# A change to a kernel

A Trainium2 kernel in Tile. Each change is traced through the code before it is run; then its result is given, and at the end why.

## The inputs

From the reference program:

~~~python
D_MODEL = 1024
BATCH = 1
SEQ = 256
DEPTH = 2
N_EVEN = (DEPTH + 1) // 2
N_ODD = DEPTH // 2
GROUP_WIDTH = D_MODEL // 2
RET_HEADS = 4
RET_HEAD_DIM = GROUP_WIDTH // RET_HEADS
RET_W = RET_HEADS * RET_HEAD_DIM
RET_THETA = 10000.0
DIFF_HEADS = 4
DIFF_HEAD_DIM = GROUP_WIDTH // (2 * DIFF_HEADS)
DIFF_V_DIM = 2 * DIFF_HEAD_DIM
DIFF_QK_W = 2 * DIFF_HEADS * DIFF_HEAD_DIM
DIFF_V_W = DIFF_HEADS * DIFF_V_DIM
ROPE_THETA = 500000.0
DIFF_ROT_DIM = DIFF_HEAD_DIM // 4
MLA_HEADS = 4
MLA_Q_RANK = 256
MLA_KV_RANK = 128
MLA_NOPE = 64
MLA_ROPE = 32
MLA_V = GROUP_WIDTH // MLA_HEADS
GLA_HEADS = 4
GLA_K_DIM = GROUP_WIDTH // 2 // GLA_HEADS
GLA_V_DIM = GROUP_WIDTH // GLA_HEADS
GLA_K_W = GLA_HEADS * GLA_K_DIM
GLA_V_W = GLA_HEADS * GLA_V_DIM
GLA_GATE_RANK = 16
GLA_TAU = 16.0
CHUNK = 64
Q_BLOCK = 128
N_GROUPS = 4
EXPERTS_PER_GROUP = 8
N_EXPERTS = N_GROUPS * EXPERTS_PER_GROUP
TOP_K_IN_GROUP = 2
D_EXPERT = 512
MOE_BLOCK = 128
ALPHA = (2.0 * DEPTH) ** 0.25
def setup_inputs(seed=0):
    out = dict(first_inputs(seed))
    for name, value in second_inputs(seed + 1).items():
        if name != "x":
            out[name + "_2"] = value
    return out
def setup_inputs(seed=0):
    import zlib
    import numpy as np
    out = dict(_drawn_inputs(seed))
    spreads = {}
    factors = {'ev_lk1': 6.237,
     'ev_lq2': 6.317,
     'ev_lk2': 2.933,
     'ev_subln': 8.0,
     'od_q_norm': 8.0,
     'od_w_uq': 3.669,
     'od_kv_norm': 8.0,
     'od_gla_w2_f': 4.565,
     'od_gla_w2_b': 4.024,
     'od_gla_norm': 8.0,
     'moe_b_grp': 8.0,
     'moe_b_exp': 8.0,
     'pool_scale_2': 8.0,
     'hgrn_norm_g_2': 8.0}
    for name, (base, spread) in spreads.items():
        noise = np.random.default_rng([zlib.crc32(name.encode()), seed]).standard_normal(out[name].shape)
        drawn = base * np.exp(spread * noise) if base else spread * noise
        out[name] = __import__('jax').numpy.asarray(drawn.astype(out[name].dtype))
    for name, factor in factors.items():
        out[name] = (out[name] * factor).astype(out[name].dtype)
    return out
~~~

## The kernel

This version passes the check below. Parts that the changes do not touch are left out, as marked.

~~~python
import math
from contextlib import ExitStack, contextmanager
import numpy as np
import concourse.bass as bass
import concourse.tile as tile
from concourse import mybir
F32 = mybir.dt.float32
F32R = mybir.dt.float32r
I32 = mybir.dt.int32
U32 = mybir.dt.uint32
AF = mybir.ActivationFunctionType
ALU = mybir.AluOpType
# ... lines 13 to 15 left out
P = 128
# ... lines 17 to 26 left out
QUARTERS = [(0, 0), (0, 1), (1, 0), (1, 1)]
HALVES = [(0, 0), (1, 0), (0, 1), (1, 1)]
class Net:
    def __init__(self, tc, es, A, ring=6):
        self.tc, self.nc, self.A = tc, tc.nc, A
        nc = self.nc
        pool = lambda name, bufs, **k: es.enter_context(tc.tile_pool(name=name, bufs=bufs, **k))
# ... lines 34 to 39 left out
        self.acc = pool("acc", 1, space=PSUM)
# ... lines 41 to 45 left out
        self.turn, self.slots = 0, []
# ... lines 47 to 70 left out
    def phase(self, slots=""):
        with ExitStack() as es:
            pool = lambda name, bufs: es.enter_context(self.tc.tile_pool(name=self.nm(name), bufs=bufs, reuse_waits="tile"))
# ... lines 74 to 81 left out
        self.turn, self.slots = 0, []
    def nm(self, s):
        self.n += 1
        return f"{s}_{self.n}"
    def load(self, src):
        slots = self.slots or [(self.ring, "w")]
# ... lines 88 to 97 left out
        elif tag[0] == "m":
            t = pool.tile([P, 2048], F32, tag=tag, name=self.nm("w"), bufs=1)
        else:
            t = pool.tile([P, KC, T], F32R, tag=tag, name=self.nm("w"), bufs=3)
# ... lines 102 to 117 left out
    def exp_ln(self, t):
        nc = self.nc
        a = nc.scalar.activation(t, t, AF.Exp, scale=-1.0)
        self.tc.add_manual_dep(a.ins, self.tables.ins.name, NO_SYNC, reason="tables")
        nc.scalar.activation(t, t, AF.Ln, bias=1.0)
    def split(self, src, n=2048, late=False):
# ... lines 124 to 126 left out
        def part(eng, a, b):
            c = slice(a, b)
            r.append(eng.tensor_tensor(lo[:, c], src[:, c], hi[:, c].bitcast(F32), ALU.subtract))
# ... lines 130 to 170 left out
    def new_xT(self):
        self.x2 = self.sb.tile([P, KC, 2, T], F32R, tag="x2", name=self.nm("x2"), bufs=1)
# ... lines 173 to 179 left out
    def put_T(self, src, blk, k0, xT):
# ... lines 181 to 185 left out
        self.fence(nc.scalar.copy(dh, pt), nc.vector.tensor_tensor(dl, pt, dh.bitcast(F32), ALU.subtract))
# ... lines 187 to 191 left out
    def load_offset(self, i):
# ... lines 193 to 196 left out
        self.nc.gpsimd.tensor_tensor(two[32:40], raw[32:40], two[32:40].bitcast(F32), ALU.subtract)
    def turned(self, out, src, j):
        self.nc.tensor.matmul(out, src, self.ident, is_transpose=True, start=j == 0, stop=False, skip_group_check=True)
    def residual(self, acc, xf, pieces=QUARTERS):
# ... lines 201 to 203 left out
    def keep_busy(self, bank, n, any=None):
        bank = bank.rearrange("p a b -> p (a b)") if len(bank.shape) == 3 else bank
        for _ in range(n):
            self.nc.tensor.matmul(bank, self.zero, self.any if any is None else any, start=True, stop=True)
    def new_xf(self):
        return self.sb.tile([P, 4, P], F32, tag="xf", name=self.nm("xf"), bufs=4)
    def norm(self, acc, ln, parts, out=None, plan=None, order=QUARTERS, first=None, idle=0):
        nc, sm = self.nc, self.sm
        V, S, G = nc.vector, nc.scalar, nc.gpsimd
# ... lines 213 to 224 left out
        def gained(blk, h):
            V.scalar_tensor_tensor(z[blk][:, h], acc[blk][h], mv[blk][:, 0:1], gain[h], ALU.subtract, ALU.mult)
        def scaled(blk, h):
            S.activation(z[blk][:, h], z[blk][:, h], AF.Copy, scale=rs[blk])
        def last(blk, h):
            V.scalar_tensor_tensor(z[blk][:, h], z[blk][:, h], rs[blk], offset[:, h], ALU.mult, ALU.add)
            (S if h else nc.sync).dma_start(out[blk * P:(blk + 1) * P, h * 512:(h + 1) * 512], z[blk][:, h])
        def busy(blk, h, n):
            pts[blk, h] = self.bank([4, P])
            self.keep_busy(pts[blk, h], n)
        def turn(blk, h):
            if (blk, h) not in pts:
                pts[blk, h] = self.bank([4, P])
            for j in range(4):
                self.turned(pts[blk, h][:, j], z[blk][:, h, j * P:(j + 1) * P], j)
            nc.tensor.matmul(pts[blk, h], offset, self.pick[:, 4 * h:4 * h + 4].unsqueeze(2).to_broadcast([P, 4, P]),
                             start=False, stop=True, skip_group_check=True)
        def whole(blk, h, eng=S):
            xf[blk][h] = self.new_xf()
            return eng.copy(xf[blk][h], pts[blk, h]) if eng is S else V.tensor_copy(xf[blk][h], pts[blk, h])
        def hi(blk, h):
            S.copy(xT[0][:, 4 * h:4 * h + 4, blk * P:(blk + 1) * P], pts[blk, h])
        def lo(blk, h):
            dh, dl = (x[:, 4 * h:4 * h + 4, blk * P:(blk + 1) * P] for x in xT)
            return V.tensor_tensor(dl, pts[blk, h], dh.bitcast(F32), ALU.subtract)
# ... lines 250 to 321 left out
    def ffn(self, pre, ln_i, out=None):
        with self.phase():
# ... lines 324 to 336 left out
            def do_down(c, hh, hl, pieces):
# ... lines 338 to 340 left out
                for blk, h in pieces:
                    s = slice((c % 2) * D + h * 512, (c % 2) * D + h * 512 + 512)
                    bs = slice(blk * P, (blk + 1) * P)
                    self.mm3(acc[blk][h], (hh[:, bs], hl[:, bs]), (dh[:, s], dl[:, s]), False, c == NFC - 1, skip_group_check=True)
# ... lines 345 to 347 left out
            def summed(h, bank):
                nc.vector.tensor_reduce(h, bank.rearrange("p i t -> p t i"), AX.X, ALU.add)
            def parted(h):
                hh = self.pb.tile([P, T], F32R, tag="hh", name=self.nm("hh"), bufs=KEPT)
                hl = self.pb.tile([P, T], F32R, tag="hl", name=self.nm("hl"), bufs=KEPT)
                two = nc.scalar.copy(hh, h), nc.vector.tensor_tensor(hl, h, hh.bitcast(F32), ALU.subtract)
# ... lines 354 to 359 left out
            for blk in range(2):
                bs = slice(blk * P, (blk + 1) * P)
# ... lines 362 to 364 left out
            for c in range(1, NFC):
# ... lines 366 to 369 left out
                for g, t in enumerate((sl, h)):
                    ps = self.ps.tile([P, 2, T], F32, tag="ps", name=self.nm("gu"))
                    for k in range(KC):
                        s = slice((g * KC + k) * P, (g * KC + k + 1) * P)
                        nc.tensor.matmul(ps, wh[:, s], x2[:, k], start=k == 0, stop=False, skip_group_check=True)
                        nc.tensor.matmul(ps[:, 0], wl[:, s], xh[:, k], start=False, stop=k == KC - 1, skip_group_check=True)
# ... lines 376 to 378 left out
                    if c == 1 and g == 0:
                        pt = self.bank([T])
# ... lines 381 to 402 left out
    def router_weights(self, wr, br):
        nc = self.nc
        w = self.ep.tile([P, KC * 40], F32, tag="wr", name=self.nm("wr"), bufs=1)
        nc.sync.dma_start(w, wr)
        bb = self.ep.tile([P, 40], F32, tag="br", name=self.nm("br"), bufs=1)
        nc.sync.dma_start(bb, br.to_broadcast([P, 40]))
        return w, bb
    def router(self, w):
# ... lines 411 to 413 left out
        L, M, R, G = tile([40], "L"), tile([32], "M", F32R), tile([32], "R"), tile([32], "G")
        cnt = sm.tile([1, 32], F32, tag="r_cnt", name=self.nm("cnt"))
        b = {}
        def logits(xf, blk, h):
            if blk == h == 0:
                bank = self.acc.tile([P, 512], F32, tag="a00", name=self.nm("pl"))
                b["pl"] = bank[:, 0:80].rearrange("p (b e) -> p b e", b=2)
                b["pr"] = bank[:, 80:176].rearrange("p (b e) -> p b e", b=3)
# ... lines 422 to 430 left out
        def choose():
            nc.vector.tensor_tensor(L, b["pl"], bb.unsqueeze(1).to_broadcast([P, 2, 40]), ALU.add)
            b["gm"], gi = top(L[:, :, 0:8], "g")
            V = tile([32], "V")
# ... lines 435 to 455 left out
        def odds():
            gm, em = b["gm"], b["em"]
            d, ge = b["d"], b["ge"] = tile([1], "d"), tile([4], "ge")
            nc.vector.tensor_tensor(ge, L[:, :, 0:4], gm[:, :, 0:1].to_broadcast([P, 2, 4]), ALU.subtract)
            nc.vector.tensor_tensor(d, em[:, :, 1:2], em[:, :, 0:1], ALU.subtract)
            nc.scalar.activation(ge, ge, AF.Exp)
            nc.scalar.activation(d, d, AF.Exp)
        def gates():
            d, ge, oh = b["d"], b["ge"], b["oh"]
            gs, s1, w1 = tile([1], "gs"), tile([1], "s1"), tile([1], "w1")
            nc.vector.tensor_reduce(gs, ge, AX.X, ALU.add)
            nc.vector.tensor_scalar(s1, d, 1.0, ALPHA, ALU.add, ALU.mult)
            nc.vector.tensor_tensor(s1, s1, gs, ALU.mult)
# ... lines 469 to 474 left out
        def more():
            nb = sm.tile([1, 33], F32, tag="r_nb", name=self.nm("nb"))
            nc.vector.tensor_scalar(nb[:, 0:32], cnt, 64.5, None, ALU.is_gt)
            for c in (128.5, 192.5):
                nc.vector.scalar_tensor_tensor(nb[:, 0:32], cnt, c, nb[:, 0:32], ALU.is_gt, ALU.add)
            nc.vector.tensor_reduce(nb[:, 32:33], nb[:, 0:32], AX.X, ALU.add)
            nbi = sm.tile([1, 33], I32, tag="r_nbi", name=self.nm("nbi"))
            nc.vector.tensor_copy(nbi, nb)
            return nbi
        return logits, choose, rank, ranked, count, odds, gates, more
    def turn_x(self, xf, blk, h):
        pt = self.bank([512])
        for j in range(4):
            self.nc.tensor.transpose(pt[:, j * P:(j + 1) * P], xf[blk][h][:, j], self.ident)
        return pt.rearrange("p (q k) -> p k q", k=KC)
    def gather_mm(self, pg, S, xr, q, start, stop):
        per = pg.shape[1]
        for j in range(per):
            for i, v in enumerate(xr):
                for b in range(2):
                    self.nc.tensor.matmul(pg[:, j], v[:, b, q * per + j], S[:, b], start=start and j + i + b == 0,
                                          stop=stop and i == len(xr) - 1 and b == 1, skip_group_check=True)
    def gather_out(self, pg, xg, q):
        per = pg.shape[1]
        dst = xg[:, q * per:(q + 1) * per]
        if q % 2:
            self.nc.vector.tensor_copy(dst, pg)
        else:
            self.nc.scalar.copy(dst, pg)
    def gather(self, S, n, xr, xg, q, s=0):
        pg = self.bank([512 // n, n])
        self.gather_mm(pg, S, xr, q, True, True)
        self.gather_out(pg[:, :, s:], xg[:, :, s:], q)
    def slot_map(self, S, gcol, h=None):
        nc = self.nc
        n = gcol.shape[-1]
        pt = self.ps.tile([P, 2 * P + n], F32, tag="ps", name=self.nm("pst"))
        for b in range(2):
            nc.tensor.transpose(pt[:, b * P:(b + 1) * P], S[:, b], self.ident)
        for b in range(2):
            nc.tensor.matmul(pt[:, 2 * P:2 * P + n], S[:, b], gcol[:, b], start=b == 0, stop=b == 1)
        maps = []
        for i in range(n):
            ST = self.pb.tile([P, 2, P], F32R, tag="ST", name=self.nm("ST"), bufs=3)
            gs = self.pb.tile([P, 1], F32, tag="gs", name=self.nm("gs"), bufs=3)
            for o in range(n):
                src, dst = (slice(64 * k, 64 * k + 64) if n == 2 else slice(0, P) for k in (i, o))
                for c in (nc.vector.tensor_copy(ST[dst], pt[src, 0:2 * P].rearrange("p (b t) -> p b t", b=2)),
                          nc.vector.tensor_copy(gs[dst], pt[src, 2 * P + i:2 * P + i + 1])):
                    if h is not None:
                        self.tc.add_manual_dep(c.ins, h.ins.name, NO_SYNC, reason="h first")
            maps.append((ST, gs))
        return maps
    def expert_in(self, pu, i, xg, ws):
        for half, w in enumerate(ws):
            for k in range(4):
                for j in range(2):
                    self.nc.tensor.matmul(pu[64 * j:64 * j + 64, i], xg[:, 4 * half + k], w[k][:, 256 * j:256 * j + 256],
                                          start=half + k == 0, stop=half == 1 and k == 3)
    def expert_act(self, pu):
# ... lines 535 to 541 stand in the diff
        ph = self.ps.tile([P, 2, P], F32, tag="ps", name=self.nm("ph"))
        for c in range(2):
            nc.tensor.transpose(ph[:, c], h.rearrange("p (f c) -> p c f", c=2)[:, c], self.ident)
# ... lines 545 to 551 stand in the diff
            for c in range(2):
# ... lines 553 to 563 stand in the diff
            y = self.pb.tile([P, 512], F32R, tag=f"y{jj}", name=self.nm("y"), bufs=1)
            nc.scalar.activation(y[r], py[r], AF.Copy, scale=gs[r])
            nc.vector.scalar_tensor_tensor(y[o], py[r], gs[r], y[r].bitcast(F32), ALU.mult, ALU.subtract)
            ys.append(y)
        return ys
    def combine(self, acc, ST, ys, which=QUARTERS):
# ... lines 570 to 579 stand in the diff
        n = len(tiles)
        for i, t in enumerate(tiles):
            m = 4 // n
            v = src.rearrange("p k (j f) -> p (k j) f", f=512)[:, m * i:m * i + m]
            self.nc.sync.dma_start(t.rearrange("p (q f) -> p q f", f=512), v)
        return [t[:, 512 * q:512 * q + 512] for t in tiles for q in range(4 // n)]
    def expert_stream(self, wg, wu, wd):
        vg = wg.rearrange("e (p k) f -> e p k f", p=P)
        vu = wu.rearrange("e (p k) f -> e p k f", p=P)
        vd = wd.rearrange("e (j p c) n -> e j p c n", j=2, p=P)
        return vg, vu, vd, [src for e in range(wg.shape[0]) for src in
                            (vg[e, :, 0:4], vg[e, :, 4:8], vu[e, :, 0:4], vu[e, :, 4:8], vd[e, 0], vd[e, 1])]
    def parted_tiles(self, tag):
        if tag == "h":
            return [self.wk.tile([P, 2048], F32R, tag="wh", name=self.nm("w")).bitcast(F32)]
        if tag == "n":
            return [self.sb.tile([P, 2, 512], F32, tag="n", name=self.nm("w")).rearrange("p a b -> p (a b)") for _ in range(2)]
        return [self.new_xf().rearrange("p a b -> p (a b)") for _ in range(4)]
    def load_early(self, tiles, router, *w):
        if not self.early:
            self.routes = self.router_weights(*router)
        for c in tiles:
            t = [self.shared_tile()] if c == "e" else self.x_halves()
            for t in t:
                self.early.append(self.load_tiles(self.expert_stream(*w)[3][1 + len(self.early)], [t]))
    def share_tile(self, n):
        self.lasting = ExitStack()
        self.ep = self.lasting.enter_context(self.tc.tile_pool(name=self.nm("ep"), bufs=n, reuse_waits="tile"))
    def free_tile(self):
        if self.ep:
            self.lasting.close()
            self.ep = None
    def shared_tile(self):
        return self.ep.tile([P, 2048], F32, tag="e", name=self.nm("e"))
    def moe(self, slots, pre, *a):
        with self.phase(slots):
            f = self._moe(pre, *a)
        self.free_tile()
        return f
    def _moe(self, pre, wg, wu, wd, ln_i):
        nc, tc = self.nc, self.tc
        E = wg.shape[0]
        vg, vu, vd, stream = self.expert_stream(wg, wu, wd)
        loaded, self.early = self.early, []
        self.turn = len(loaded)
        first = stream[0]
        del stream[:1 + self.turn]
        def fetch(n):
            for _ in range(min(n, len(stream))):
                if len(stream) <= 6 * (E - 9):
                    self.turn += next(i for i in range(len(self.slots)) if self.slots[(self.turn + i) % len(self.slots)][0])
                pool, tag = self.slots[self.turn % len(self.slots)]
                if pool:
                    loaded.append(self.quarters(self.load(stream.pop(0))))
                else:
                    self.turn += 1
                    loaded.append(self.load_tiles(stream.pop(0), self.parted_tiles(tag)))
        w = self.routes
        fetch(len(self.slots) - 3 - self.turn)
        def one_hot(e0, R):
            S = self.pb.tile([P, 2, 4, 64], F32R, tag="S", name=self.nm("S"))
            for b in range(2):
                nc.vector.tensor_tensor(S[:, b], self.iota1.unsqueeze(1).to_broadcast([P, 4, 64]),
                                        R[:, b, e0:e0 + 4].unsqueeze(2).to_broadcast([P, 4, 64]), ALU.is_equal)
            return S
# ... lines 645 to 647 left out
        flat = lambda S: S.rearrange("p b e s -> p b (e s)")
        logits, choose, rank, ranked, count, odds, gates, more = self.router(w)
        xr = [self.wk.tile([P, 2, KC, P], F32R, tag="wl", name=self.nm("xr")) for _ in range(2)]
        AC, V = nc.scalar, nc.vector
        b0 = {}
        def plan(xf, turn, whole):
# ... lines 654 to 656 left out
                    x0.append(self.sb.tile([P, 2, 512], F32, tag="n", name=self.nm("x0")).rearrange("p a b -> p (a b)").rearrange("p (k f) -> p k f", k=KC))
                AC.copy(half(x0[blk], h), pt[blk, h])
            def hi(blk):
                AC.copy(xr[0][:, blk], x0[blk])
            def lo(blk):
                V.tensor_tensor(xr[1][:, blk], x0[blk], xr[0][:, blk].bitcast(F32), ALU.subtract)
            pt, x0 = {}, []
            for h in range(2):
                whole(0, h)
                logits(xf, 0, h)
                turn(1, h)
            whole(1, 0)
            whole(1, 1, V)
            pt[0, 0] = self.turn_x(xf, 0, 0)
            logits(xf, 1, 0)
            logits(xf, 1, 1)
            raw(0, 0)
            for q in QUARTERS[1:]:
                pt[q] = self.turn_x(xf, *q)
                raw(*q)
            hi(0)
            choose()
            acc = b0["acc"] = self.accs()
            self.residual(acc, xf, QUARTERS[1:3])
            R = b0["R"] = rank()
            odds()
            hi(1)
            ranked()
            S0 = self.pb.tile([P, 2, 64], F32, tag="sl", name=self.nm("S0"), bufs=1)
            V.tensor_tensor(S0, self.iota1.unsqueeze(1).to_broadcast([P, 2, 64]), R[:, :, 0:1].to_broadcast([P, 2, 64]), ALU.is_equal)
            self.residual(acc, xf, QUARTERS[3:])
            count()
            xg = b0["xg"] = xg_tile()
            for g in range(2):
                pg = self.bank([4, 64])
                for k in range(4):
                    for b in range(2):
                        nc.tensor.matmul(pg[:, k], x0[b][:, 4 * g + k], S0[:, b], start=k + b == 0, stop=b == 1, skip_group_check=True)
                (V.tensor_copy if g else AC.copy)(xg[:, 4 * g:4 * g + 4, 0:64], pg)
            self.residual(acc, xf, QUARTERS[:1])
            b0["S"] = one_hot(0, R)
            b0["G"] = gates()
            for blk in range(2):
                lo(blk)
            b0["nbi"] = more()
        def overflow():
            total = nc.values_load(nbi[0:1, 32:33], min_val=0, max_val=96)
            with tc.If(total > 0):
                ov = [self.sb.tile([P, 2, 512], F32, tag="n", name=self.nm("ov")) for _ in range(2)]
                for t in ov:
                    nc.vector.memset(t, 0.0)
                ow = self.wk.tile([P, 2048], F32R, tag="wh", name=self.nm("ow")).bitcast(F32)
                with tc.For_i(0, E, 1) as e:
                    n_e = nc.values_load(nbi[0:1, bass.ds(e, 1)], min_val=0, max_val=3)
                    with tc.For_i(0, n_e, 1) as b:
                        rb = self.pb.tile([P, 2], F32, tag="orb", name=self.nm("orb"))
                        bv = self.pb.tile([P, 1], F32, tag="obv", name=self.nm("obv"))
                        gc = self.pb.tile([P, 2, 1], F32, tag="ogc", name=self.nm("ogc"))
                        nc.vector.tensor_copy(rb, R[:, :, bass.ds(e, 1)])
                        nc.vector.tensor_copy(gc, G[:, :, bass.ds(e, 1)])
# ... lines 717 to 723 stand in the diff
                        self.gather(oS[:, :, 0], 64, xr, ox, 0)
                        (ST, gs), = self.slot_map(flat(oS).bitcast(F32), gc)
                        def again(v, k):
                            for i in range(2):
                                src = v[bass.ds(e, 1), :, 4 * i:4 * i + 4] if k == 4 else v[bass.ds(e, 1), i]
                                nc.scalar.dma_start(ow.rearrange("p (k f) -> p k f", k=k), src.rearrange("o p k f -> (o p) k f"))
                                yield self.quarters(ow)
                        pu = self.bank([2, 256])
                        for i, v in enumerate((vg, vu)):
                            self.expert_in(pu, i, ox, again(v, 4))
                        hT = self.expert_turn(self.expert_act(pu)[0])
                        y = self.expert_down(hT, again(vd, 2), gs)
                        for i in range(2):
                            for j in range(2):
                                po = self.bank([512])
                                nc.tensor.matmul(po, ST[:, i], y[j], start=True, stop=True)
                                nc.vector.tensor_tensor(ov[i][:, j], ov[i][:, j], po, ALU.add)
                for i in range(2):
                    for j in range(2):
                        nc.tensor.matmul(acc[i][j], self.ident, ov[i][:, j], start=False, stop=False, skip_group_check=True)
        pre(plan=plan)
        self.load_offset(ln_i)
        loaded.insert(0, self.load_tiles(first, self.parted_tiles("h")))
        fetch(3)
        acc, R, S, xg, G, nbi = (b0[k] for k in ("acc", "R", "S", "xg", "G", "nbi"))
        nxt, pend = None, None
        for e in range(E):
            fetch(6 - len(loaded))
            ws = [loaded.pop(0) for _ in range(6)]
            if e == E - 1:
                self.slots = []
                self.prepare(True)
                ln = self.load_gain(ln_i)
            i = e % 4
            if i == 0 and nxt:
# ... lines 759 to 772 stand in the diff
                    maps = self.slot_map(flat(S[:, :, i:i + 2]).bitcast(F32), G[:, :, e:e + 2], last)
                ST, gs = maps[i % 2]
                ahead, then = [], []
                if nxt:
                    ahead.append(lambda: self.gather(flat(nxt[0]), 256, xr, nxt[1], i))
                if pend:
                    add = [lambda q=q: self.combine(acc, *pend, [q]) for q in QUARTERS]
                    n = 1 if nxt else 2
                    ahead += add[:n]
                    then += add[n:]
                if e == 0:
                    three = [lambda q=q: self.gather(flat(S), 256, xr, xg, q, 64) for q in range(4)]
                    ahead, then, end = three[:1], three[1:2], three[2:] + ahead
                for f in ahead:
                    f()
# ... lines 788 to 794 stand in the diff
        return lambda **k: self.norm(acc, ln, [lambda b=b: self.combine_last(acc, *pend, b) for b in range(2)], idle=12, **k)
    def pair(self):
        self.pairs = 1 - self.pairs
        return [self.acc.tile([P, 512], F32, tag=f"a{self.pairs}{h}", name=self.nm("pr")) for h in range(2)]
    def granule_tok(self, x, k0, outs, first, last, blks=(0, 1), w=None, **k):
        n = outs[0].shape[-1]
        wh, wl = w or self.take()
        for blk in blks:
            bs = slice(blk * P, (blk + 1) * P)
            for j in range(4):
                s = slice(j * n, (j + 1) * n)
                self.mm3(outs[blk], (x[0][:, k0 + j, bs], x[1][:, k0 + j, bs]), (wh[:, s], wl[:, s]),
                         first and j == 0, last and j == 3, **k)
    def granule_feat(self, x, k0, outs, first, last):
        wh, wl = self.take()
        for c in range(4):
            for j in range(4):
                s = slice(j * 512 + c * P, j * 512 + c * P + P)
                self.mm3(outs[c // 2][:, c % 2], (wh[:, s], wl[:, s]), (x[0][:, k0 + j], x[1][:, k0 + j]),
                         first and j == 0 and c % 2 == 0, last and j == 3, skip_group_check=True)
    def first_slab(self, pre, n=512, whole=False):
        self.pairs = 1
        o = [t[:, :n] for t in self.pair()]
        def first(x, blk, h, i, end, ks=range(4)):
            for k in () if h else ks:
                w = self.ready[k // 4][i % 2]
                j = k % 4 * n
                self.nc.tensor.matmul(o[blk], x[i // 2][:, k, blk * P:(blk + 1) * P], w[:, j:j + n], start=i == k == 0, stop=end and k == KC - 1)
        xf, x = pre(first=first)
        for _ in range(1 + whole):
            self.take()
        return xf, x, o
    def rest_slab(self, x, o):
        self.granule_tok(x, 4, o, False, True)
    def slab(self, x, between=(), n=512, feat=False):
        o = [t[:, :n] for t in self.pair()]
        if feat:
            o = [t.rearrange("p (c t) -> p c t", c=2) for t in o]
        f = self.granule_feat if feat else self.granule_tok
        f(x, 0, o, True, False)
        for g in between:
            g()
        f(x, 4, o, False, True)
        return o
    def out_proj(self, mT, ks, acc, ends=None, late=True, both=False):
        skip = dict(skip_group_check=True)
        o = lambda h: [acc[0][h], acc[1][h]]
        if both:
            v = self.take()
            zero = lambda b: self.granule_tok(mT, 4 * ks, o(0), False, not ends, (b,), v, **skip)
        else:
            self.granule_tok(mT, 4 * ks, o(0), False, not ends, **skip)
        w = self.take(late and not ends)
        one = lambda b: self.granule_tok(mT, 4 * ks, o(1), False, not ends, (b,), w, **skip)
        if not ends and both:
            return [lambda b=b: (zero(b), one(b)) for b in range(2)]
        if not ends:
            return [lambda b=b: one(b) for b in range(2)]
        for b in range(2):
            one(b), ends(b)
    def bank(self, shape):
        return self.ps.tile([P] + shape, F32, tag="ps", name=self.nm("ps"))
    def evac(self, dst, src, i, scale=1.0):
        if i % 2:
            return self.nc.vector.tensor_scalar(dst, src, float(scale), None, ALU.mult)
        return self.nc.scalar.activation(dst, src, AF.Copy, scale=float(scale))
# ... lines 861 to 868 left out
    def mean_square_scale(self, z, heads, width, eps, center):
# ... lines 870 to 872 left out
        for blk in range(2):
            for h in range(heads):
                st = sm.tile([P, 6], F32, tag="mss", name=self.nm("mss"), bufs=4)
# ... lines 876 to 883 left out
    def softmax_parts(self, s, scale):
# ... lines 885 to 887 left out
        e = self.pb.tile([P, 2, T], F32, tag="sme", name=self.nm("sme"), bufs=4)
        nc.vector.tensor_reduce(m, s, AX.X, ALU.max)
        nc.vector.tensor_scalar(m, m, -float(scale), None, ALU.mult)
        for b in range(2):
            nc.scalar.activation(e[:, b], s[:, b], AF.Exp, bias=m[:, b:b + 1], scale=float(scale), accum_out=l[:, b:b + 1])
# ... lines 893 to 895 left out
    def transpose_p(self, p):
        nc = self.nc
        pt = self.bank([2, T])
# ... lines 899 to 904 left out
    def rope_tok(self, z, cs, heads, half, eng=None):
        eng = eng or self.nc.gpsimd
        t = self.pb.tile([P, 4, heads, half], F32, tag="rope", name=self.nm("rope"), bufs=1)
        for b in range(2):
# ... lines 909 to 911 left out
            t = self.pb.tile([P, 4, heads, half], F32, tag="rope", name=self.nm("rope"), bufs=1)
            for i, (u, v) in enumerate(((x1, c), (x2, s), (x2, c), (x1, s))):
                eng.tensor_tensor(t[:, i], u, v, ALU.mult)
            eng.tensor_tensor(x1, t[:, 0], t[:, 1], ALU.subtract)
# ... lines 916 to 920 left out
    def _mixer0(self, pre, ln_i, early=lambda t: None):
        nc, A = self.nc, self.A
        pb, p1 = self.pb, self.p1
# ... lines 924 to 943 left out
        def decays(last):
# ... lines 945 to 947 left out
            for h in range(4):
                t = pb.tile([P, 2, T], F32, tag="sme", name=self.nm("dtmp"), bufs=4)
# ... lines 950 to 956 left out
        def lam():
# ... lines 958 to 960 left out
            nc.gpsimd.tensor_tensor(nlam, ls[:, 1:2], ls[:, 0:1], ALU.subtract)
# ... lines 962 to 969 left out
        def turn(z, zT):
            for h2 in range(2):
                pt = self.bank([2, T])
# ... lines 973 to 979 left out
        def scores(h):
            e, r = [], []
            for i in range(2):
                rows = slice(64 * i, 64 * i + 64)
                s = self.bank([2, T])
# ... lines 985 to 990 left out
            for b in range(2):
                nc.scalar.activation(e[0][:, b], e[0][:, b], AF.Copy, scale=r[0][:, b:b + 1])
# ... lines 993 to 996 left out
        def values(p, v, o, h):
            if not o:
                o[0] = pb.tile([P, 2, 512], F32, tag="dqk", name=self.nm("o"))
            po = self.bank([2, P])
# ... lines 1001 to 1012 left out
        def rotary(i, o2):
            cb = rot[:, 0].unsqueeze(1).to_broadcast([P, 2, T])
            sb = rot[:, 1].unsqueeze(1).to_broadcast([P, 2, T])
            for c2 in range(2):
                z = qk[:, i, 2 * c2:2 * c2 + 2]
                zs = o2[c2]
                zz = pb.tile([P, 2, T], F32, tag="sme", name=self.nm("zz"), bufs=4)
# ... lines 1020 to 1023 left out
        def ret_scores(h):
            st = self.bank([2, T])
            for sb in range(2):
                nc.tensor.matmul(st[:, sb], kT[:, h, sb * P:(sb + 1) * P], qT[:, h], start=True, stop=True)
            rT[h] = pb.tile([P, 2, T], F32, tag="sme", name=self.nm("rpT"), bufs=4)
            nc.vector.scalar_tensor_tensor(rT[h], st, float(RET_SCALE), decay[h], ALU.mult, ALU.mult)
        def ret_norm():
            o = ro[0]
            mean, rs = self.mean_square_scale([o[:, 0], o[:, 1]], 4, P, EPS_LN, True)
            for b in range(2):
                for h in range(4):
                    sl = o[:, b, h * P:(h + 1) * P]
                    nc.vector.tensor_scalar(sl, sl, mean[:, 4 * b + h:4 * b + h + 1], rs[:, 4 * b + h:4 * b + h + 1], ALU.subtract, ALU.mult)
# ... lines 1037 to 1061 left out
        acc = self.accs()
# ... lines 1063 to 1076 left out
    def decay_sums(self, g, cum, rev):
        out = []
        for b in range(2):
            ps = self.bank([3, P])
# ... lines 1081 to 1084 left out
    def decay_factors(self, g, cum, qT, kT, rev, scale, most, lim):
        nc, pb = self.nc, self.pb
        sums = self.decay_sums(g, cum, rev)
        mid = pb.tile([P, T], F32, tag="mid", name=self.nm("mid"))
        e = pb.tile([P, 4, T], F32, tag="dfe", name=self.nm("dfe"), bufs=1)
        for b in range(2):
            bs = slice(b * P, (b + 1) * P)
# ... lines 1092 to 1094 left out
            for j in range(2):
                nc.scalar.activation(e[:, order[j], bs], m23[:, j], AF.Exp, scale=float(scale))
        nc.scalar.activation(e[:, 0], mid, AF.Exp, scale=float(scale))
        nc.scalar.activation(e[:, 1], mid, AF.Exp, scale=-float(scale))
# ... lines 1099 to 1108 left out
    def decay_scores(self, f, heads, rev):
        banks = [self.bank([2, T]) for _ in heads]
        q, k, x2, x3 = range(4)
        for F in banks:
            self.nc.tensor.matmul(F.rearrange("p a (c t) -> p (a c) t", t=P), self.zero, self.any, start=True, stop=False, skip_group_check=True)
        def piece(part, sb, lhs, s, rhs, t):
            for rows, F in zip(heads, banks):
                self.nc.tensor.matmul(F[part, sb, t], f[rows, lhs, s], f[rows, rhs, t], start=False, stop=False, skip_group_check=True)
        for b in range(2):
            for c in range(2):
                o = 128 * b + 64 * c
                far = slice(o, o + 64)
                for h in range(2):
                    s = slice(o + 32 * h, o + 32 * h + 32)
                    near = slice(o, o + 32) if rev else slice(o + 32, o + 64)
                    piece(slice(64 * c + 32 * h, 64 * c + 32 * h + 32), b, k, s, q, far if (h == 1) == rev else near)
            h0, h1 = slice(128 * b, 128 * b + 64), slice(128 * b + 64, 128 * b + 128)
            s, t = (h1, h0) if rev else (h0, h1)
            piece(slice(64, 128) if rev else slice(0, 64), b, x2, s, x2, t)
        b0, b1 = slice(0, 128), slice(128, 256)
        s, t = (b1, b0) if rev else (b0, b1)
        piece(slice(0, 128), 1 if rev else 0, x3, s, x3, t)
# ... lines 1131 to 1142 left out
    def decay_exact(self, n, g, cum, qT, kT, rev, scale, heads):
        nc, tc, pb = self.nc, self.tc, self.pb
        sums = self.decay_sums(g, cum, rev)
        C = pb.tile([P, T], F32, tag="dxc", name=self.nm("dxc"), bufs=1)
# ... lines 1147 to 1149 left out
        for _ in heads:
            SF.append(pb.tile([P, 2, T], F32, tag="sme", name=self.nm("sf"), bufs=4))
            nc.vector.memset(SF[-1], 0.0)
        blocks = lambda z: z.rearrange("p (n i) -> p n i", i=64)
        with tc.For_i(0, n, 1) as j:
# ... lines 1155 to 1160 left out
            w = pb.tile([P, T], F32, tag="dxw", name=self.nm("dxw"), bufs=1)
            nc.vector.tensor_tensor(blocks(w), blocks(C), cj.to_broadcast([P, 4, 64]), ALU.subtract)
            nc.vector.tensor_scalar(w, w, 0.0, None, ALU.min)
            nc.scalar.activation(w, w, AF.Exp, scale=float(scale))
            nc.vector.tensor_tensor(w, w, qT, ALU.mult)
            nc.vector.tensor_tensor(blocks(w), blocks(w), kj.to_broadcast([P, 4, 64]), ALU.mult)
            for (rows, _), sf in zip(heads, SF):
                ps = self.bank([T])
                nc.tensor.matmul(ps, self.ones[rows], w[rows], start=True, stop=True)
                for b in range(2):
                    for c in range(2):
                        s = slice(128 * b + 64 * c, 128 * b + 64 * c + 64)
                        nc.vector.scalar_tensor_tensor(sf[:, b, s], ps[:, s], oh[:, c:c + 1], sf[:, b, s], ALU.mult, ALU.add)
        mask = pb.tile([P, 2, T], F32, tag="sme", name=self.nm("maskx"), bufs=4)
        nc.vector.memset(mask, 0.0)
        for b in range(2):
            for c in range(2):
                p = slice(64 * c, 64 * c + 64)
                t = slice(128 * b + 64 * c, 128 * b + 64 * c + 64)
# ... lines 1180 to 1189 left out
    def _mixer1(self, pre, ln_i, early=lambda t: None):
        nc, A = self.nc, self.A
        pb, p1 = self.pb, self.p1
# ... lines 1193 to 1223 left out
        def gates():
# ... lines 1225 to 1228 left out
            for b in range(2):
                pz = self.bank([512])
# ... lines 1231 to 1234 left out
        def latents():
            _, rq = self.mean_square_scale([c[:, b, 0:256] for b in range(2)], 1, 256, EPS_RMS, False)
            _, rk = self.mean_square_scale([c[:, b, 256:384] for b in range(2)], 1, 128, EPS_RMS, False)
            for b in range(2):
                for (s, r, w) in ((slice(0, 256), rq, qn), (slice(256, 384), rk, kvn)):
                    nc.vector.scalar_tensor_tensor(c[:, b, s], c[:, b, s], r[:, b:b + 1], w, ALU.mult, ALU.mult)
            self.rope_tok(kr, cs16, 1, 16)
        def turn_latents():
            for b in range(2):
                pt = self.bank([3, P])
# ... lines 1245 to 1247 left out
        def expand(b):
            bs = slice(b * P, (b + 1) * P)
            pq = self.bank([4, 96])
# ... lines 1251 to 1253 left out
            for h2 in range(2):
                pk = self.bank([2, 192])
# ... lines 1256 to 1259 left out
        def turn(i, z):
            for h2 in range(2):
                pt = self.bank([2, T])
# ... lines 1263 to 1267 left out
        def scores(h):
            s = self.bank([2, T])
# ... lines 1270 to 1272 left out
            for b in range(2):
                nc.scalar.activation(e[:, b], e[:, b], AF.Copy, scale=r[:, b:b + 1])
# ... lines 1275 to 1277 left out
        def values(h):
            po = self.bank([T])
# ... lines 1280 to 1282 left out
            nc.vector.tensor_tensor(mT[1][:, h], po, mT[0][:, h].bitcast(F32), ALU.subtract)
        gT = p1.tile([P, 4, T], F32, name=self.nm("gT"))
        gvg = p2.tile([P, 2, 2, 512], F32, name=self.nm("gvg"))
        def turn_gqk(z):
            for j2 in range(2):
                pt = self.bank([2, T])
# ... lines 1289 to 1300 left out
        def decay(u):
            ch, d = u // 2, 1 - u % 2
            for j, F in enumerate(self.decay_scores(fs[u], [slice(64 * j, 64 * j + 64) for j in range(2)], d == 1)):
# ... lines 1304 to 1331 left out
        acc = self.accs()
# ... lines 1333 to 1340 left out
        with self.tc.If(steps > 0):
            for ch in range(2):
                for d in range(2):
                    self.decay_exact(steps, *args(d, ch), 1.0 / 16.0,
                                     [(slice(64 * j, 64 * j + 64), PT[2 * ch + j]) for j in range(2)])
# ... lines 1346 to 1356 left out
    def gated_heads(self, PT, vg, causal):
        nc, sm = self.nc, self.sm
        go = self.sb.tile([P, 2, 512], F32, tag="n", name=self.nm("go"))
        heads = [slice(h * P, (h + 1) * P) for h in range(4)]
        po = [self.bank([4, P]) for _ in range(2)]
# ... lines 1362 to 1366 left out
        for b in range(2):
            mv = sm.tile([P, 4, 2], F32, tag="ghv", name=self.nm("ghv"))
            for h in range(4):
                st = sm.tile([P, 6], F32, tag="mss", name=self.nm("mss"), bufs=4)
# ... lines 1371 to 1379 left out
    def log_sigmoid(self, out, z, bias=None):
        nc = self.nc
        t = self.pb.tile([P, 512], F32, tag="sme", name=self.nm("lst"), bufs=4)
# ... lines 1383 to 1388 left out
        nc.vector.scalar_tensor_tensor(out, out, 0.0, t, ALU.min, ALU.subtract)
# ... lines 1390 to 1392 left out
    def _mixer2(self, pre, layer, ln_i):
        nc, A = self.nc, self.A
        pb, p1 = self.pb, self.p1
# ... lines 1396 to 1417 left out
        if layer:
            dd = p1.tile([P, 2, 4], F32, name=self.nm("lbd"))
            lt = p1.tile([P, 2, 4], F32, name=self.nm("lbt"))
            nc.gpsimd.tensor_tensor(dd[:, 0], lbp[:, 1], lbp[:, 0], ALU.subtract)
            nc.gpsimd.tensor_tensor(dd[:, 1], lbp[:, 0], lbp[:, 1], ALU.subtract)
            nc.scalar.activation(lt, dd, AF.Abs)
            self.exp_ln(lt)
            nc.vector.scalar_tensor_tensor(lt, dd, 0.0, lt, ALU.min, ALU.subtract)
            ldiff = p1.tile([P, 4], F32, name=self.nm("ldiff"))
            nc.vector.tensor_tensor(ldiff, lt[:, 1], lt[:, 0], ALU.subtract)
# ... lines 1428 to 1430 left out
        def gates(o2):
            for c2 in range(2):
                hs = slice(2 * c2, 2 * c2 + 2)
                z, out = o2[c2], lf[:, hs]
                t = pb.tile([P, 2, T], F32, tag="sme", name=self.nm("lsf"), bufs=4)
# ... lines 1436 to 1438 left out
                nc.vector.scalar_tensor_tensor(out, z, 0.0, t, ALU.min, ALU.subtract)
                if not layer:
                    nc.scalar.activation(kT[:, hs], kT[:, hs], AF.Exp, scale=-1.0)
                    continue
                for j in range(2):
                    h = 2 * c2 + j
                    nc.scalar.activation(kT[:, h], kT[:, h], AF.Exp, scale=-1.0, bias=lt[:, 1, h:h + 1])
# ... lines 1446 to 1452 left out
        def turn_gates(b):
            pt = self.bank([512])
# ... lines 1455 to 1464 left out
        def decay(h):
            F, = self.decay_scores(fs[h], [slice(0, P)], False)
            nc.vector.copy_predicated(PT[h], mask, F)
        pls = {}
        def means(gi):
            pp = self.bank([T])
            gs = slice(gi * P, (gi + 1) * P)
            nc.tensor.matmul(pp[:, 0:144], u[:, 0, gs], band[:, gi, 0:144], start=True, stop=False, skip_group_check=True)
            nc.tensor.matmul(pp[:, 128:256], u[:, 1, gs], band[:, gi, 144:272], start=False, stop=True, skip_group_check=True)
            pls[gi] = pb.tile([P, T], F32, tag="pl", name=self.nm("pl"))
            self.evac(pls[gi], pp, gi)
        def mapped(gi):
            py = self.bank([T])
            nc.tensor.matmul(py, pw[:, gi], pls[gi], start=True, stop=True)
            nc.scalar.activation(mT[0][:, gi], py, AF.Copy, scale=psc[:, gi:gi + 1])
            nc.vector.scalar_tensor_tensor(mT[1][:, gi], py, psc[:, gi:gi + 1], mT[0][:, gi].bitcast(F32), ALU.mult, ALU.subtract)
# ... lines 1481 to 1501 left out
        acc = self.accs()
# ... lines 1503 to 1505 left out
        skip = dict(skip_group_check=True)
# ... lines 1507 to 1509 left out
        with self.tc.If(steps > 0):
            for h in range(4):
                self.decay_exact(steps, *args(h), 1.0, [(slice(0, P), PT[h])])
# ... lines 1513 to 1521 left out
    def start(self, src):
        def pre(first):
# ... lines 1524 to 1528 left out
            halves = [slice(0, 1024), slice(1024, 2048)]
            with self.tc.manual_schedule():
                def load_x(blk, h, eng=nc.sync):
                    eng.dma_start(x[blk][:, h], src[blk * P:(blk + 1) * P, h * 512:(h + 1) * 512])
                def turn(blk, h):
                    pt = pts[blk, h] = self.bank([4, P])
                    for j in range(4):
                        nc.tensor.transpose(pt[:, j], x[blk][:, h, j * P:(j + 1) * P], self.ident)
                def x_parts(h):
# ... lines 1538 to 1540 left out
                    for blk in range(2):
                        nc.vector.tensor_tensor(dst[blk][1], pts[blk, h], dst[blk][0].bitcast(F32), ALU.subtract)
# ... lines 1543 to 1545 left out
                def w_parts(i, c):
                    hi, lo = self.ready[i]
                    nc.scalar.copy(hi[:, c], w[i][:, c])
                    nc.vector.tensor_tensor(lo[:, c], w[i][:, c], hi[:, c].bitcast(F32), ALU.subtract)
# ... lines 1550 to 1581 left out
                for i, c in enumerate(halves):
# ... lines 1583 to 1625 left out
    same, up = r // 64 == i // 64, i >= 64
# ... lines 1627 to 1757 left out
~~~

## The check

Each version is built for the chip and then run in the instruction-level simulator with its race detector on. The run must end, and the outputs must be finite and agree with the reference within bounds. A version can fail by a data race, a semaphore race, a deadlock, NaN or inf, wrong values, a read of memory that it has not written, or a refusal by the build. The simulator fills memory that was never written with NaN and refuses most reads of bytes that still belong to an earlier tile. Tile gives a tile its slot at its first write; tiles of one tag take their slots in the order in which the code first writes them, while other ready work may be reordered; a deadlock over slots is found when the kernel is built. The race detector takes semaphore waits and drains, with what follows from them, as order. Queue order serves between TensorE's matmuls and transposes, except in the row-tile case below; on another engine it does not order a compute instruction's write after an earlier compute instruction's read, whatever the distance. It also counts as data races, when nothing orders them, two engines on one PSUM bank and 32-partition quadrant, reads included; two matmuls from different row tiles of one tiling mode into one bank and quadrant; and two Pool instructions in which different Q7 cores both read or both write the same 16 partitions, the cores being counted from each operand's start partition. A wait on an engine's compute instruction covers its earlier compute instructions. Most reads of SBUF or PSUM bytes last written under another tensor's name are refused, padding included.

## Change 1, to the kernel above

~~~diff
--- before.py
+++ after.py
@@ -535,7 +535,7 @@
         nc = self.nc
         sl = self.pb.tile([P, 256], F32, tag="sl", name=self.nm("sl"), bufs=1)
         nc.scalar.activation(sl, pu[:, 0], AF.Silu)
-        h = self.pb.tile([P, 256], F32, tag="h", name=self.nm("h"))
+        h = self.pb.tile([P, 256], F32, tag="h", name=self.nm("h"), bufs=1)
         return h, nc.vector.tensor_tensor(h, sl, pu[:, 1], ALU.mult)
     def expert_turn(self, h):
         nc = self.nc
@@ -545,7 +545,20 @@
         hT = self.pb.tile([P, 2, P], F32, tag="hT", name=self.nm("hT"), bufs=1)
         nc.scalar.copy(hT, ph)
         return hT
-    def expert_down(self, hT, wd, gs, plain=False):
+    def expert_last(self, hT, wd, gs):
+        nc = self.nc
+        y = [self.pb.tile([P, 512], F32R, tag=f"y{i}", name=self.nm("y"), bufs=1) for i in range(2)]
+        for s in (slice(0, 256), slice(256, 512)):
+            py = self.bank([256])
+            for j, w in enumerate(wd):
+                for c in range(2):
+                    for jj in range(2):
+                        nc.tensor.matmul(py[64 * jj:64 * jj + 64], hT[:, c, 64 * j:64 * j + 64], w[2 * c + jj][:, s],
+                                         start=j + c == 0, stop=j + c == 2)
+            nc.scalar.activation(y[0][:, s], py, AF.Copy, scale=gs)
+            nc.vector.scalar_tensor_tensor(y[1][:, s], py, gs, y[0][:, s].bitcast(F32), ALU.mult, ALU.subtract)
+        return y
+    def expert_down(self, hT, wd, gs):
         nc = self.nc
         py = self.ps.tile([P, 512], F32, tag="ps", name=self.nm("py"))
         for j, w in enumerate(wd):
@@ -553,11 +566,6 @@
                 for jj in range(2):
                     nc.tensor.matmul(py[64 * jj:64 * jj + 64], hT[:, c, 64 * j:64 * j + 64], w[2 * c + jj],
                                      start=j + c == 0, stop=j + c == 2)
-        if plain:
-            yh, yl = (self.pb.tile([P, 512], F32R, tag=f"y{i}", name=self.nm("y"), bufs=1) for i in range(2))
-            nc.scalar.activation(yh, py, AF.Copy, scale=gs)
-            nc.vector.scalar_tensor_tensor(yl, py, gs, yh.bitcast(F32), ALU.mult, ALU.subtract)
-            return yh, yl
         ys = []
         for jj in range(2):
             r, o = (slice(64 * i, 64 * i + 64) for i in (jj, 1 - jj))
@@ -570,10 +578,11 @@
         for b, j in which:
             self.nc.tensor.matmul(acc[b][j], ST[:, b], ys[j], start=False, stop=False, skip_group_check=True)
     def combine_last(self, acc, ST, y, b):
-        for i, v in enumerate(y):
-            for j in range(2):
-                r = slice(64 * j, 64 * j + 64)
-                self.nc.tensor.matmul(acc[b][j], ST[r, b], v[r], start=False, stop=i == 1, skip_group_check=True)
+        for s in (slice(0, 256), slice(256, 512)):
+            for i, v in enumerate(y):
+                for j in range(2):
+                    r = slice(64 * j, 64 * j + 64)
+                    self.nc.tensor.matmul(acc[b][j][:, s], ST[r, b], v[r, s], start=False, stop=i == 1, skip_group_check=True)
     def quarters(self, t):
         return [t[:, 512 * q:512 * q + 512] for q in range(4)]
     def load_tiles(self, src, tiles):
@@ -717,7 +726,7 @@
                         nc.vector.tensor_copy(bv, self.iota1[:, bass.ds(b, 1)])
                         nc.vector.tensor_scalar(bv, bv, 64.0, None, ALU.mult)
                         nc.vector.tensor_scalar(rb, rb, bv, None, ALU.subtract)
-                        oS = self.pb.tile([P, 2, 2, 64], F32R, tag="S", name=self.nm("S"))
+                        oS = self.pb.tile([P, 2, 2, 64], F32R, tag="oS", name=self.nm("oS"), bufs=1)
                         for i in range(2):
                             nc.vector.tensor_scalar(oS[:, i], self.iota1.unsqueeze(1).to_broadcast([P, 2, 64]), rb[:, i:i + 1], None, ALU.is_equal)
                         ox = self.pb.tile([P, KC, 64], F32, tag="y0", name=self.nm("oxg"), bufs=1)
@@ -759,14 +768,14 @@
                 S, xg = nxt
             x_e = xg[:, :, 64 * i:64 * i + 64]
             with tc.manual_schedule(engines={PE}):
+                if e == E - 8:
+                    self.combine(acc, *pend)
+                    pend = None
+                    overflow()
                 pu = self.bank([2, 256])
                 self.expert_in(pu, 0, x_e, ws[0:2])
                 self.expert_in(pu, 1, x_e, ws[2:4])
                 h, last = self.expert_act(pu)
-                if e == E - 3:
-                    self.combine(acc, *pend)
-                    pend = None
-                    overflow()
                 if i == 0:
                     nxt = (one_hot(e + 4, R), xg_tile()) if e + 4 < E else None
                 if i % 2 == 0:
@@ -788,7 +797,7 @@
                 hT = self.expert_turn(h)
                 for f in then:
                     f()
-                pend = ST, self.expert_down(hT, ws[4:6], gs, e == E - 1)
+                pend = ST, (self.expert_last if e == E - 1 else self.expert_down)(hT, ws[4:6], gs)
                 if e == 0:
                     for f in end:
                         f()
~~~

### Trace

1. Hunks, in order.
   - `expert_act`: tag `h` in `pb` goes to `bufs=1`, [P,256] F32.
   - New `expert_last`: tags `y0`/`y1`, two `self.bank([256])` PSUM tiles, columns 0:256 then 256:512. `expert_down` loses `plain`.
   - `combine_last`: the acc banks get two column halves, each over `y[0]`, `y[1]` and two row halves.
   - `overflow`: the one-hot tile moves from tag `S` to new tag `oS`, `bufs=1`, [P,2,2,64].
   - `_moe`: combine, `pend = None` and `overflow()` move from e == E-3 after `expert_act` to e == E-8 before `pu`.
   - The last trip calls `expert_last`, the others `expert_down`.

2. Space. `oS` costs 2·2·64·4 = 1024 bytes per partition. `h` is 256·4 = 1024 bytes per slot and drops from the pool default to one. At e = 0, `S` is live while `one_hot(4, R)` writes the next one, and both have tag `S` at the pool default, so that default is at least 2. The saving is at least 1024 bytes, so the net growth is at most zero.

3. Can one `h` slot lock up? Trip e: `expert_act` writes h, and `expert_turn(h)` reads it with two transposes into `ph`. Trip e+1 writes h only after its `expert_in`, later in PE order than those transposes. The copies in `slot_map` wait for `last` of the same trip, which is the h write itself, and that write needs only `sl`, `pu` and the previous transposes. No edge runs back. At the old site trip 29's h was live across the If, where the overflow's own `expert_act` would have needed a second slot. At the new site (e = 24) trip 23's h has been transposed and trip 24's is not yet written. Inside the loop, the h of one pass is read by `expert_turn` before the next pass writes. The single slot suffices in both places.

4. The move, with E = 32: e = 24, i = 0. At the top of the trip `S, xg = nxt` takes the tiles for experts 24 to 27. `nxt = (one_hot(28, R), xg_tile())` comes after `overflow()`, and the new xg is written by the gather, whose matmuls stand behind the If in the PE order, so one xg is live during the If. At the old e = 29, xg for 28 to 31 was live and nxt was None: the same count. The body of `xg_tile` is in lines left out, but the live count of its tiles at the If does not grow.

5. Do `ov` (tag `n`, two) and `ow` (tag `wh`) still find slots at trip 24? The parted slots are skipped once `len(stream) <= 6 * (E - 9)` = 138. The stream starts with at most 191 entries, so the skip begins after roughly 54 loads, about expert 9. Each trip consumes six, so those loads were read long before 24. `prepare(True)` and `load_gain` run only at e = 31. The fetches for 25 onward come after the If in program order. `ws` of trip 24 is now live in full over the If, but it lies in the ring slots, and nothing printed in the If allocates from those.

6. Tag `y0` holds `ox` in the If. `self.combine(acc, *pend)` reads trip 23's y0 and y1 in all four quarters before `overflow()`, so both are released. In the loop `ox` is read by `expert_in` before `expert_down` first writes the new y0. [P,8,64] F32 is 2048 bytes, the size of [P,512]. After the If, trip 24 writes y0 once the loop's last `po` matmuls have read it. ST and gs have three slots: trip 23's ST is finished after the combine, the overflow takes one, and trip 24's two maps follow. `hT` and `sl` with one slot each are idle at this point.

7. Sums at the new place. Trip 23's contribution is added by the early combine; `pend` is None, so trip 24 adds no quarter and its `ahead` holds only the gather for q = 0 of nxt. Trip 25 adds pend of 24, and trips 25 to 27 gather q = 1 to 3. No expert is lost or doubled. The identity matmuls that add `ov` use start=False on acc, which still holds residual plus earlier experts. `xr`, R, G and nbi were all written in `plan`, which ran before the expert loop. `again` inside `overflow` closes over its own `e`.

8. `oS`: who writes it? `for i in range(2)` writes `oS[:, i]`, all [P,2,64], before `oS[:, :, 0]` and `flat(oS)` are read. `flat(oS)` is [P,2,128], so `slot_map`'s two transposes and the gcol matmuls read written bytes. The tag has no other user.

9. `expert_last`, s = 0:256. `py` is [P,256] in one bank. At j = c = 0, jj = 0 starts partitions 0-63 and jj = 1 starts 64-127. The Trainium skill's PSUM page gives the zero region as the bank times the quadrants written, so quadrants 0-1 and 2-3 are cleared separately and neither start disturbs the other group. Next come (0,1), (1,0) and (1,1) with start False; stop falls at j+c = 2. All K = 128, so no two row tiles meet. The second s takes a new `ps` tile with its own start. `wd` is walked twice: at e = 31 it is `ws[4:6]`, a list whose entries are lists of quarters, so the second walk is not empty. The generator `again(vd, 2)` goes only to `expert_down`, which walks it once.

10. Evacuation. ScalarE reads py and writes `y[0][:, s]`; VectorE reads the same py and that y half. Is this two engines on one bank at once? The VectorE operand `y[0][:, s]` is what ScalarE produces, so it waits for completion. The next ScalarE op reads another bank and writes columns 256:512, disjoint from VectorE's read. Operands: one PSUM tensor input, gs an SBUF [P,1] scalar, F32R outputs in SBUF. Trip 30's y0 and y1 must be free: at e = 31 nxt is None, so n = 2 and all four quarters of pend run in `ahead` and `then`, before `expert_last`.

11. `combine_last`. `py[64*jj:...]` holds output half jj, because `w[2 * c + jj]` does. `v[r, s]` with r of half j goes to `acc[b][j][:, s]`: the same half and the same columns, once for hi and once for lo. Trips over s = 2, i = 2, j = 2 cover all 512 columns once for each of hi and lo. Row tile 0 writes only bank (b,0) and row tile 64 only (b,1), so no bank takes both. stop=True on the first column half precedes start=False writes to the second half; the PSUM page records that `last_mm` has no effect, and `skip_group_check` is set. The has_written bits of all 512 columns are set by the earlier full-width sums, so these add.

12. Weighing. No fault was found. The riskiest new access is `ox` and the loop's tiles at e = 24 in single slots; it is closed by `self.combine(acc, *pend)` standing before `overflow()` and by `expert_act(pu)` of trip 24 standing after it. Some uncertainty remains over the hidden slot tables. The forecast is that the version passes.

Verdict before the run: it passes the check (chance of passing: 88 in 100).

### Result

The version passed the check. It also gave the right result on a Trainium2 chip.

## Why change 1 passed

A near version deadlocked:

~~~text
DeadlockException: Deadlock detected!
Tile h_762_4192 (needed by I-4054, BassTileConditionalBlock from kernel.py::713) is waiting for a slot of tag 'h' of pool 'pb_230' (bufs=1); all of that tag's slots are held by h_747_4034.
If the tiles on a line above must be live at the same time, raise bufs= for their tag or give some of them another tag.
  line 1763, in kernel: with tile.TileContext(nc) as tc:
~~~

From that version to this one:

~~~diff
--- before.py
+++ after.py
@@ -769,12 +769,12 @@
             x_e = xg[:, :, 64 * i:64 * i + 64]
             with tc.manual_schedule(engines={PE}):
+                if e == E - 8:
+                    self.combine(acc, *pend)
+                    pend = None
+                    overflow()
                 pu = self.bank([2, 256])
                 self.expert_in(pu, 0, x_e, ws[0:2])
                 self.expert_in(pu, 1, x_e, ws[2:4])
                 h, last = self.expert_act(pu)
-                if e == E - 7:
-                    self.combine(acc, *pend)
-                    pend = None
-                    overflow()
                 if i == 0:
                     nxt = (one_hot(e + 4, R), xg_tile()) if e + 4 < E else None
~~~

The place most likely to break is tag `h`, which this change cuts to `bufs=1`. `overflow()` calls `self.expert_act(pu)` inside its loop, so its If needs a slot of `h`. The near version ran the block at `e == E - 7`, after the trip's own `h, last = self.expert_act(pu)`. That trip's `h` was already written, but its readers, the transposes of `hT = self.expert_turn(h)`, come later in the PE order that `manual_schedule(engines={PE})` fixes. The If waited for the slot, and the slot waited for transposes behind the If. The message says this: a tile `h_762_4192`, needed by a `BassTileConditionalBlock`, waits while `h_747_4034` holds the only slot.

Here `if e == E - 8:` with `self.combine(acc, *pend)`, `pend = None` and `overflow()` stands before `pu` and `expert_act`. Trip 23's `h` has been transposed and trip 24's is not yet written, so the slot is free. The early combine also frees `y0` for `ox`, but the near version had that as well. What differs is the order of block and `expert_act`, together with the trip (25 against 24). The deciding rule, that a slot is freed only after its tile's last reader and that the If is placed as one unit, rests on the message and the code's order.

The trace in hindsight. The forecast was right, and step 3 decided it. It said the old site kept trip 29's `h` live across the If, which would need "a second slot". The near version's message confirms this for trip 25.

The counts hold: 1024 bytes for `oS`, 2048 for `ox`, 192 - 138 = 54 entries gone before the parted slots are skipped, which is nine experts.

Step 4 rested on the unprinted `xg_tile`, step 5 on unprinted slot tables. The pass settles that these slots can be allocated at trip 24, and settles the space doubt. The split `expert_last` and `combine_last` also gave right values in the simulator and on the chip. Whether the inputs made the overflow loop run is not shown.

To carry over. When a tag is cut to one slot, find every conditional block whose body allocates that tag. Check that no tile of the tag is written before the block and read only after it in a fixed engine order.
